# A change to a kernel

A Trainium2 kernel in Tile. Each change is traced through the code before it is run; then its result is given, and at the end why.

## The inputs

From the reference program:

~~~python
D_MODEL = 4096
BATCH = 1
SEQ = 256
DEPTH = 1
PLE_DIM = 256
HEAD_DIM = 128
D_MIX = D_MODEL
D_GDN = D_MIX // 2
D_ATT = D_MIX - D_GDN
GDN_V_HEADS = D_GDN // HEAD_DIM
GDN_K_HEADS = GDN_V_HEADS // 2
GDN_KEY_DIM = GDN_K_HEADS * HEAD_DIM
CONV_WIDTH = 5
CONV_DIM = 2 * GDN_KEY_DIM + D_GDN
GDN_CHUNK = 64
ATT_HEADS = D_ATT // HEAD_DIM
DILATED_PATTERNS = ((128, 1), (512, 4), (2048, 16))
ROPE_THETA = 10000.0
LN_EPS = 1e-5
RMS_EPS = 1e-6
NEG_INF = -1e30
SPLITS = (GDN_KEY_DIM, GDN_KEY_DIM, D_GDN, D_GDN, 2 * GDN_V_HEADS, 2 * GDN_V_HEADS,
          D_ATT, D_ATT, D_ATT, D_ATT)
N_IN = sum(SPLITS)
SPLIT_POINTS = tuple(int(c) for c in np.cumsum(SPLITS)[:-1])
kernel_name = 'hybrid_gdn_dilated_attention_encoder_layer'
_first_inputs = setup_inputs
_narrow_inputs = setup_inputs
~~~

The reference program's inputs, by name, type and shape:

~~~text
x: float32 [1, 256, 4096]
p: float32 [1, 1, 256, 256]
w_in: float32 [1, 4096, 14400]
conv_w: float32 [1, 5, 4096]
a_log: float32 [1, 2, 16]
dt_bias: float32 [1, 2, 16]
gdn_norm_w: float32 [1, 128]
w_out: float32 [1, 4096, 4096]
ln1_g: float32 [1, 4096]
ln1_b: float32 [1, 4096]
w_ple_gate: float32 [1, 4096, 4096]
w_ple_up: float32 [1, 256, 4096]
ln2_g: float32 [1, 4096]
ln2_b: float32 [1, 4096]
~~~

## The kernel

This version passes the check below. Parts that the changes do not touch are left out, as marked.

~~~python
from contextlib import ExitStack
import numpy as np
import concourse.bass as bass
import concourse.tile as tile
from concourse import mybir
F32 = mybir.dt.float32
F32R = mybir.dt.float32r
I32 = mybir.dt.int32
AF = mybir.ActivationFunctionType
ALU = mybir.AluOpType
AX = mybir.AxisListType
PSUM = bass.MemoryType.PSUM
P = 128
SEQ = 256
D = 4096
KT = D // P
NC = 512
KC = 2
NCH = KT // KC
NPAIR = 4
ALPHA = float(2.0 ** 0.25)
ISQ = float(128.0 ** -0.5)
L2_EPS = 1e-6
RMS_EPS = 1e-6
LN_EPS = 1e-5
PACE = 1.1
ZB = 1
def _const_layout():
    off, o = {}, 0
    for name, n in (
        ("ident", 128), ("m1", 256), ("m2", 256), ("lnc", 512), ("cos", 256), ("sin", 256),
        ("up32", 32), ("i32", 32), ("quad", 4), ("one", 2),
    ):
        off[name] = (o, n)
        o += n
    return off, o
COFF, CLEN = _const_layout()
def _constants():
# ... lines 39 to 58 left out
    c["one"] = np.ones((P, 2))
    return np.ascontiguousarray(np.concatenate([np.asarray(c[n], np.float32) for n in COFF], 1))
class Kernel:
    def __init__(self, tc, a, out):
        self.tc, self.nc, self.a, self.out = tc, tc.nc, a, out
        self.fg, self.bg = [], []
    def mmul(self, out, **kw):
        self.tc.keep_in_program_order(self.nc.tensor.matmul(out, **kw))
    def trans(self, out, in_, ident):
        self.tc.keep_in_program_order(self.nc.tensor.transpose(out, in_, ident))
    def slot(self):
        for q in (self.fg, self.bg):
            if not q:
                continue
            q[0][1] -= 1
            while q and q[0][1] <= 0:
                try:
                    q[0][1] = next(q[0][0])
                except StopIteration:
                    q.pop(0)
            if self.fg:
                break
    def later(self, gen, q=None):
        (self.bg if q is None else q).append([gen, 1])
    def drain(self):
        while self.bg or self.fg:
            self.slot()
    def prep(self, place=None):
        if not self.wq:
            return
        src, shape = self.wq.pop(0)
        nc = self.nc
        raw = self.wp.tile([P, KC * NC], F32, tag="raw", name="raw", bufs=3)
        nc.sync.dma_start(raw, src)
        if place is None:
            wh = self.wp.tile([P, KC * NC], F32R, tag="wh", name="wh", bufs=3)
            wl = self.wp.tile([P, KC * NC], F32R, tag="wl", name="wl", bufs=3)
        else:
            wh = self.xp.tile([P, KC * NC], F32R, tag=f"xh{place}", name="wh")
            wl = self.xp.tile([P, KC * NC], F32R, tag=f"xl{place}", name="wl")
        nc.scalar.copy(wh, raw)
        nc.vector.tensor_tensor(wl, raw, wh.bitcast(F32), op=ALU.subtract)
        m = shape[1]
        self.ready.append((wh.rearrange("p (k n) -> p k n", n=m), wl.rearrange("p (k n) -> p k n", n=m)))
    def chunk(self):
        while len(self.ready) < 3 and self.wq:
            self.prep()
        return self.ready.pop(0)
    def mm(self, accs, w, lhs, kts, first, last, ts=(0, 1), n=slice(0, NC)):
        wh, wl = w
        for j, kt in enumerate(kts):
            for t in ts:
                h, l = lhs(kt, t)
                s = first and j == 0
                e = last and j == len(kts) - 1
                self.mmul(accs[t][:, n], lhsT=h, rhs=wh[:, j, n], start=s, stop=False)
                self.mmul(accs[t][:, n], lhsT=h, rhs=wl[:, j, n], start=False, stop=False)
                self.mmul(accs[t][:, n], lhsT=l, rhs=wh[:, j, n], start=False, stop=e)
            self.slot()
    def group(self, lhs, accs=None, chunks=range(NCH), first=True, last=True, hook=None):
        accs = accs or self.accs()
        chunks = list(chunks)
        for c in chunks:
            self.mm(accs, self.chunk(), lhs, [2 * c, 2 * c + 1],
                    first and c == chunks[0], last and c == chunks[-1])
            if hook:
                hook(c)
        return accs
    def accs(self):
        return [self.pa.tile([P, NC], F32, tag="acc", name="acc") for _ in range(2)]
    def ps(self, *dims):
        t = self.pm.tile([P, NC], F32, tag="mx", name="mx")
        if len(dims) == 2:
            return t.rearrange("p (a b) -> p a b", b=dims[1])[:, :dims[0]]
        if len(dims) == 3:
            return t.rearrange("p (a b c) -> p a b c", b=dims[1], c=dims[2])[:, :dims[0]]
        return t
    def split(self, h, l, src):
        self.nc.scalar.copy(h, src)
        self.nc.vector.tensor_tensor(l, src, h.bitcast(F32), op=ALU.subtract)
    def rsqrt(self, x, n, pool, name="rs"):
        nc = self.nc
        tile = lambda k, dt=F32: pool.tile([P, n], dt, tag=name + k, name=name + k, bufs=2)
        hi, y0, t, t2, y1, r = tile("i", I32), tile("y", I32), tile("t"), tile("u"), tile("f"), tile("r")
        V = nc.vector
        V.tensor_scalar(hi, x.bitcast(I32), 1, None, op0=ALU.logical_shift_right)
        V.tensor_scalar(y0, hi, -1.0, float(0x5F3759DF), op0=ALU.mult, op1=ALU.add)
        y = y0.bitcast(F32)
        V.tensor_tensor(t, y, y, op=ALU.mult)
        V.scalar_tensor_tensor(t, t, -0.1875, x, op0=ALU.mult, op1=ALU.mult)
        V.scalar_tensor_tensor(y1, t, 0.5625, y, op0=ALU.add, op1=ALU.mult)
        V.tensor_tensor(t2, y1, y1, op=ALU.mult)
        V.scalar_tensor_tensor(t2, t2, 64.0 / 9, x, op0=ALU.mult, op1=ALU.mult)
        V.scalar_tensor_tensor(t, t2, -10.0 / 3, t2, op0=ALU.add, op1=ALU.mult)
        V.scalar_tensor_tensor(r, t, 5.0, y1, op0=ALU.add, op1=ALU.mult)
        return r
    def cst(self, name, *dims):
        o, n = COFF[name]
        t = self.consts[:, o:o + n]
        if len(dims) == 2:
            return t.rearrange("p (a b) -> p a b", b=dims[1])
        if len(dims) == 3:
            return t.rearrange("p (a b c) -> p a b c", b=dims[1], c=dims[2])
        return t
    def gates(self, acc):
        nc, cp, sp = self.nc, self.cp, self.mp
        tmp = sp.tile([P, 512], F32, tag="th", name="g_tmp", bufs=2)
        ab = tmp[:, 0:128].rearrange("p (a b) -> p a b", a=2)
        abT = sp.tile([64, SEQ], F32, tag="th", name="abT", bufs=2)
# ... lines 168 to 177 left out
        self.g = cp.tile([P, 2, 2, 16], F32, name="g")
        self.beta = cp.tile([P, 2, 2, 16], F32, name="beta")
        g2 = self.g.rearrange("p t d h -> p t (d h)")
        b2 = self.beta.rearrange("p t d h -> p t (d h)")
        V = nc.vector
        nc.scalar.activation(na, vec[:, 32:64], AF.Exp)
        V.tensor_tensor(w[0], ab[:, :, 0:32], vec[:, 0:32].unsqueeze(1).to_broadcast([P, 2, 32]), op=ALU.add)
        V.scalar_tensor_tensor(w[1], w[0], -1.0, w[0], op0=ALU.mult, op1=ALU.max)
        nc.scalar.activation(w[1], w[1], AF.Exp, scale=-1.0)
        V.tensor_scalar(w[2], w[1], 2.0, None, op0=ALU.add)
        V.reciprocal(w[2], w[2])
        V.tensor_tensor(w[1], w[1], w[2], op=ALU.mult)
        V.tensor_tensor(w[2], w[1], w[1], op=ALU.mult)
        V.tensor_scalar(w[3], w[2], 1.0 / 17, 1.0 / 15, op0=ALU.mult, op1=ALU.add)
        for k in (13, 11, 9, 7, 5, 3, 1):
            if k % 4 == 1:
                yield 1
            V.tensor_tensor(w[3], w[3], w[2], op=ALU.mult)
            V.tensor_scalar(w[3], w[3], 1.0 / k, None, op0=ALU.add)
        V.scalar_tensor_tensor(w[3], w[1], 2.0, w[3], op0=ALU.mult, op1=ALU.mult)
        V.scalar_tensor_tensor(w[3], w[0], 0.0, w[3], op0=ALU.max, op1=ALU.add)
        V.scalar_tensor_tensor(g2, w[3], -1.0, na.unsqueeze(1).to_broadcast([P, 2, 32]), op0=ALU.mult, op1=ALU.mult)
        V.tensor_scalar(w[0], ab[:, :, 32:64], -1.0, 80.0, op0=ALU.mult, op1=ALU.min)
        nc.scalar.activation(w[0], w[0], AF.Exp)
        V.tensor_scalar(w[0], w[0], 1.0, None, op0=ALU.add)
        V.reciprocal(b2, w[0])
        self.gh = cp.tile([P, 2, 2, 16], F32R, name="gh")
        self.gl = cp.tile([P, 2, 2, 16], F32R, name="gl")
        self.split(self.gh, self.gl, self.g)
        self.m1r = cp.tile([P, 2, P], F32R, name="m1r")
# ... lines 208 to 211 left out
        for d in range(2):
            a, b = d, 1 - d
            self.mmul(pe[:, d], lhsT=m2[:, d], rhs=self.g[:, b, d], start=True, stop=True)
            self.mmul(pe[:, 2 + d], lhsT=m1[:, d], rhs=self.g[:, a, d], start=True, stop=True)
        self.E = cp.tile([P, 4, 16], F32, name="E")
        self.nEd = cp.tile([P, 2, 16], F32, name="nEd")
# ... lines 218 to 220 left out
    def conv_silu(self, nat, base, i, dst):
# ... lines 222 to 227 left out
        cv = mp.tile([P, 2, SEQ], F32, tag="cv", name="cv", bufs=1)
        ws = [self.convw[:, base + i + c] for c in range(2)]
        for c in range(2):
            nc.scalar.activation(cv[:, c], ps[:, c], AF.Copy, scale=ws[c][:, 2:3])
        for j in (0, 1, 3, 4):
            s = j - 2
            lo, hi = max(0, -s), SEQ - max(0, s)
            for c in range(2):
                nc.vector.scalar_tensor_tensor(
                    cv[:, c, lo:hi], ps[:, c, lo + s:hi + s], ws[c][:, j:j + 1], cv[:, c, lo:hi], op0=ALU.mult, op1=ALU.add)
            yield 1
        th = mp.tile([P, 2, SEQ], F32, tag="th", name="th", bufs=2)
# ... lines 240 to 242 left out
    def gdn_kq(self, st, p, nat):
        nc, mp = self.nc, self.mp
        st.kqT = mp.tile([P, 2, 2, SEQ], F32, tag="kqT", name="kqT", bufs=1)
        for kh in range(2):
            yield from self.conv_silu(nat, p * 8, 2 * kh, st.kqT[:, kh])
        sq = mp.tile([P, 8, P], F32, tag="Q", name="sq", bufs=2)
# ... lines 249 to 254 left out
        S = mp.tile([P, 8], F32, tag="st_S", name="st_S", bufs=2)
# ... lines 256 to 258 left out
        st.vsc = mp.tile([P, 2, 2, 2], F32, tag="st_v", name="st_v", bufs=2)
        nc.vector.scalar_tensor_tensor(st.vsc.rearrange("p a b c -> p (a b c)"), S, 0.5, rs, op0=ALU.mult, op1=ALU.mult)
        r2 = mp.tile([P, 2, 2, 2], F32, tag="st_r2", name="st_r2", bufs=2)
        nc.vector.tensor_tensor(r2.rearrange("p a b c -> p (a b c)"), rs, rs, op=ALU.mult)
        st.rq = mp.tile([P, 2, 2, 2], F32, tag="st_q", name="st_q", bufs=2)
        nc.vector.tensor_scalar(st.rq.rearrange("p a b c -> p (a b c)"), rs, ISQ, None, op0=ALU.mult)
        st.c = mp.tile([P, 2, 2, 4], F32, tag="st_c", name="st_c", bufs=2)
# ... lines 266 to 270 left out
        st.ce = mp.tile([P, 2, 4], F32, tag="st_ce", name="st_ce", bufs=2)
# ... lines 272 to 274 left out
    def gdn_v(self, st, p, nat):
        nc, mp = self.nc, self.mp
        ident = self.cst("ident")
        st.V = mp.tile([P, 2, 4, P], F32, tag="V", name="V", bufs=1)
        for kh in range(2):
            vT = mp.tile([P, 2, SEQ], F32, tag="kqm", name="vT", bufs=2)
# ... lines 281 to 288 left out
    def delta(self, st, p, os_):
        nc, mp = self.nc, self.mp
        m2 = self.cst("m2", 2, P)
        KH = range(2)
# ... lines 293 to 296 left out
        for kh in KH:
            kq = st.kqT[:, kh]
            kx = mp.tile([P, 6, P], F32, tag="kx", name="kx", bufs=2)
            kd.append(kx[:, 0:2])
            ko.append(kx[:, 2:6].rearrange("p (j a) c -> p j a c", a=2))
            kqm.append(mp.tile([P, 2, 2, P], F32, tag="kqm", name="kqm", bufs=2))
# ... lines 303 to 311 left out
        for kh in KH:
            for d in range(2):
                G = mp.tile([P, 2, 2, 2, P], F32R, tag=("X", "Y")[d], name="G", bufs=2)
# ... lines 315 to 321 left out
        F, B, Q = [], [], []
        for kh in KH:
            fb = mp.tile([P, 2, 4, P], F32, tag="fb", name="fb", bufs=2)
# ... lines 325 to 335 left out
        b32 = mp.tile([P, 2, 4, 32], F32, tag="b32", name="b32", bufs=1)
        bs = mp.tile([P, 2, 8, 32], F32, tag="bs", name="bs", bufs=1)
        z = mp.tile([P, 2, 8, 32], F32, tag="z", name="z", bufs=1)
        r = mp.tile([P, 2, 8, 32], F32, tag="r", name="r", bufs=1)
        cr = mp.tile([P, 2, 8, 32], F32, tag="cr", name="cr", bufs=1)
# ... lines 341 to 357 left out
        fill = []
        for kh in KH:
            Q.append(mp.tile([P, 2, 4, P], F32, tag="Q", name="Q", bufs=2))
# ... lines 361 to 377 left out
        X = [mp.tile([P, 4, 2, P], F32, tag="X", name="X", bufs=2) for kh in KH]
        Y = [mp.tile([P, 4, 2, P], F32, tag="Y", name="Y", bufs=2) for kh in KH]
# ... lines 380 to 392 left out
        def runs(x, i):
            v = x[:, i]
            return bass.AP(tensor=v.tensor, offset=v.offset, ap=[list(v.ap[0]), [64, 2], [160, 2], [1, 32]])
        halves = lambda x, i: x[:, i].rearrange("p d (a c) -> p (d a) c", a=2)[:, 0:4:3]
        sub = lambda x, n: x.rearrange("p (a b c) -> p a b c", b=2, c=32) if n == 32 else x.rearrange("p (a c) -> p a c", a=2)
        for n, pick in ((32, runs), (64, halves)):
            S = []
            for kh in KH:
# ... lines 401 to 403 left out
                S.append(mp.tile([P, 4, P], F32, tag="S", name="S", bufs=2))
# ... lines 405 to 426 left out
        DH = [(d, h) for d in range(2) for h in range(2)]
        wa, us = [], []
        for kh in KH:
# ... lines 430 to 432 left out
            wu = mp.tile([P, 2, 2, 2, P], F32, tag="X", name="wu", bufs=2)
# ... lines 434 to 442 left out
        for kh in KH:
# ... lines 444 to 448 left out
            vb.append(mp.tile([P, 2, 2, P], F32, tag="S", name="vb", bufs=2))
# ... lines 450 to 457 left out
        for kh in KH:
# ... lines 459 to 461 left out
            wb.append(mp.tile([P, 2, 2, P], F32, tag="kqm", name="wb", bufs=2))
# ... lines 463 to 474 left out
    def gdn_rest(self, st, p):
        nc, mp = self.nc, self.mp
        ident = self.cst("ident")
        ms = mp.tile([P, 2, 2, 2], F32, tag="ms", name="ms", bufs=2)
        os_ = [mp.tile([P, 2, 2, P], F32, tag=f"o{kh}", name="o", bufs=1) for kh in range(2)]
        yield from self.delta(st, p, os_)
        for kh in range(2):
            sq = mp.tile([P, P], F32, tag="sqo", name="sqo", bufs=2)
# ... lines 483 to 486 left out
        t1 = mp.tile([P, 2, 2, 2], F32, tag="f_t", name="f_t", bufs=1)
        f = mp.tile([P, 2, 2, 2], F32, tag="f_f", name="f_f", bufs=1)
# ... lines 489 to 497 left out
        yt = mp.tile([P, 4, SEQ], F32, tag="yt", name="yt", bufs=1)
# ... lines 499 to 516 left out
    def keep(self, i, yt):
        if i % 4 < 3:
            self.nc.sync.dma_start(self.yd[i], yt.rearrange("p a b -> p (a b)"))
        else:
            self.ylast[i] = yt
    def zgate(self, accs, zs):
        nc = self.nc
        for t in range(2):
            th = self.mp.tile([P, 2 * SEQ], F32, tag="th", name="thz", bufs=2)
            nc.scalar.activation(th, accs[t], AF.Tanh, scale=0.5)
            nc.vector.scalar_tensor_tensor(zs[:, t], th, 1.0, accs[t], op0=ALU.add, op1=ALU.mult)
            yield 1
    def rope(self, accs, dst):
        nc = self.nc
        cos, sin = self.cst("cos", 2, P), self.cst("sin", 2, 2, 64)
        for t in range(2):
            x = accs[t].rearrange("p (h d) -> p h d", d=P)
            d = dst[:, t].rearrange("p (h d) -> p h d", d=P)
            tmp = self.mp.tile([P, 4, P], F32, tag="th", name="rtmp", bufs=2)
            nc.vector.tensor_tensor(d, x, cos[:, t].unsqueeze(1).to_broadcast([P, 4, P]), op=ALU.mult)
            for k in range(2):
                nc.vector.tensor_tensor(
                    tmp[:, :, k * 64:(k + 1) * 64], x[:, :, (1 - k) * 64:(2 - k) * 64],
                    sin[:, t, k].unsqueeze(1).to_broadcast([P, 4, 64]), op=ALU.mult)
            nc.vector.tensor_tensor(d, d, tmp, op=ALU.add)
            yield 2
    def att_T(self, st, nat, name, scale):
        nc = self.nc
        ident = self.cst("ident")
        dst = self.mp.tile([P, 4, SEQ], F32, tag="fb", name=name + "T", bufs=2)
        for hp in range(2):
            ps = self.ps(2, SEQ)
            for c in range(2):
                for t in range(2):
                    h = 2 * hp + c
                    self.trans(ps[:, c, t * P:(t + 1) * P], nat[:, t, h * P:(h + 1) * P], ident)
            nc.scalar.mul(dst[:, 2 * hp:2 * hp + 2], ps, scale)
            yield 1
        setattr(st, name, dst)
    def att_scores(self, st):
# ... lines 557 to 559 left out
        st.pt = []
        st.den = mp.tile([P, 4, 2], F32, tag="den", name="den", bufs=2)
        def scores(h):
            ps = self.ps(2, SEQ)
            for t in range(2):
                self.mmul(ps[:, t], lhsT=st.q[:, h, t * P:(t + 1) * P], rhs=st.k[:, h], start=True, stop=True)
            sm = mp.tile([P, 2, SEQ], F32, tag="S", name="sm", bufs=2)
            nm = mp.tile([P, 2], F32, tag="nm", name="nm", bufs=2)
            nc.vector.tensor_tensor(sm, ps, lnc, op=ALU.add)
            nc.vector.tensor_reduce(nm, sm, axis=AX.X, op=ALU.max, negate=True)
            for t in range(2):
                nc.scalar.activation(sm[:, t], sm[:, t], AF.Exp, bias=nm[:, t:t + 1], accum_out=st.den[:, h, t:t + 1])
            return sm
        sms = []
        for h in range(5):
            if h < 4:
                sms.append(scores(h))
                yield 2
            if h:
# ... lines 579 to 582 left out
                if h % 2:
                    pp = mp.tile([P, 2, 2, SEQ], F32, tag="X", name="pT", bufs=2)
                nc.scalar.copy(pp[:, 1 - h % 2], pt)
                st.pt.append(pp[:, 1 - h % 2])
                yield 1
    def att_av(self, st, b):
# ... lines 589 to 591 left out
        rd = mp.tile([P, 4, 2], F32, tag="rd", name="rd", bufs=2)
        nc.vector.reciprocal(rd, st.den)
        yt = mp.tile([P, 4, SEQ], F32, tag="nat", name="yt", bufs=2)
        for hp in range(2):
# ... lines 596 to 603 left out
            yn = mp.tile([P, 2, 2, P], F32, tag="kqm", name="yn", bufs=2)
# ... lines 605 to 611 left out
            for c in range(2):
                for t in range(2):
                    self.trans(pt[:, c, t * P:(t + 1) * P], yn[:, c, t], ident)
            nc.scalar.mul(yt[:, 2 * hp:2 * hp + 2], pt, 0.5)
            yield 1
        self.keep(4 + b, yt)
    def build(self):
        nc, tc, a = self.nc, self.tc, self.a
        with ExitStack() as ctx:
            self.cp = ctx.enter_context(tc.tile_pool(name="cp", bufs=1))
            self.xp = ctx.enter_context(tc.tile_pool(name="xp", bufs=1))
            dp = ctx.enter_context(tc.tile_pool(name="dp", bufs=1, space=bass.MemoryType.DRAM))
            self.yd = {i: dp.tile([P, 4 * SEQ], F32, name=f"yd{i}") for i in (0, 1, 2, 4, 5, 6)}
            self.ylast = {}
            self.wp = ctx.enter_context(tc.tile_pool(name="wp", bufs=1))
            self.pa = ctx.enter_context(tc.tile_pool(name="pa", bufs=4, space=PSUM))
            self.pm = ctx.enter_context(tc.tile_pool(name="pm", bufs=4, space=PSUM))
            with tc.tile_pool(name="mp", bufs=1) as self.mp:
                self.mixer()
            with tc.tile_pool(name="lp", bufs=1) as self.lp:
                self.tail()
    def xtiles(self):
        h, l = {}, {}
        def new(i):
            h[i] = self.xp.tile([P, 4, SEQ], F32R, tag=f"xh{i}", name=f"xh{i}")
            l[i] = self.xp.tile([P, 4, SEQ], F32R, tag=f"xl{i}", name=f"xl{i}")
        lhs = lambda kt, t: (h[kt // 4][:, kt % 4, t * P:(t + 1) * P], l[kt // 4][:, kt % 4, t * P:(t + 1) * P])
        return h, l, lhs, new
    def mixer(self):
        nc, a = self.nc, self.a
        self.ready = []
        big = lambda name, g, cs=range(NCH): [(a[name][g, c], (KC, NC)) for c in cs]
        self.wq = big("w1", 0) + [(a["wab"][i], (16, 64)) for i in range(2)]
        for g in range(1, 28):
            self.wq += big("w1", g)
        parts = ([0, 1, 2, 3, 4, 5, 8, 9, 10, 11, 12, 13], [6, 7, 14, 15])
        for cs in parts:
            for g in range(2):
                self.wq += big("w2", g, cs)
        for g in range(2, 8):
            self.wq += big("w2", g)
        self.wq += [(a["wup"][g], (KC, NC)) for g in range(4)]
        for g in range(8):
            self.wq += big("w3", g)
            if g < 4:
                self.wq.append((a["wup"][4 + g], (KC, NC)))
        xh, xl, lhs, new = self.xtiles()
        accs = self.accs()
        self.consts = self.cp.tile([P, CLEN], F32, name="consts")
        self.convw = self.cp.tile([P, 32, 5], F32, name="convw")
        self.normw = self.cp.tile([P, 1], F32, name="normw")
        self.lnT = self.cp.tile([P, 2, KT], F32, name="lnT")
        def load_x(i):
            raw = self.mp.tile([P, 2, SEQ], F32, tag="nat", name="xraw", bufs=2)
            nc.sync.dma_start(raw, a["xT"][i])
            if i % 2 == 0:
                new(i // 2)
            r = slice(2 * (i % 2), 2 * (i % 2) + 2)
            self.split(xh[i // 2][:, r], xl[i // 2][:, r], raw)
        for i in range(NCH):
            load_x(i)
            self.prep()
            if i:
                self.mm(accs, self.ready.pop(0), lhs, [2 * i - 2, 2 * i - 1], i == 1, False)
            if i == 8:
                nc.sync.dma_start(self.consts, a["consts"])
                nc.sync.dma_start(self.convw, a["convw"])
                nc.sync.dma_start(self.normw, a["normw"])
                nc.sync.dma_start(self.lnT, a["lnT"])
        self.mm(accs, self.chunk(), lhs, [2 * NCH - 2, 2 * NCH - 1], False, True)
        yh, yl, self.lhs_y, newy = self.xtiles()
        def ysplit(c):
            if c % 2 == 0 and c // 2 - 1 in (0, 1, 2, 4, 5, 6):
                i = c // 2 - 1
                raw = self.wp.tile([P, 4, SEQ], F32, tag="raw", name="yraw", bufs=3)
                nc.sync.dma_start(raw.rearrange("p a b -> p (a b)"), self.yd[i])
                newy(i)
                self.split(yh[i], yl[i], raw)
        class St:
            pass
        for b in range(4):
            st, sa = St(), St()
            for part in range(7):
                if b or part:
                    accs = self.group(lhs, hook=ysplit if (b, part) == (3, 6) else None)
                if part < 2:
                    nat = self.mp.tile([P, 2, NC], F32, tag="nat", name="nat", bufs=2)
                    for t in range(2):
                        nc.scalar.copy(nat[:, t], accs[t])
                    if b == 0 and part == 0:
                        gacc = self.ps()[0:64, 0:SEQ]
                        for c in range(2):
                            wh, wl = self.chunk()
                            for j in range(16):
                                kt = 16 * c + j
                                h, l = xh[kt // 4][:, kt % 4], xl[kt // 4][:, kt % 4]
                                for k, (w, x) in enumerate(((wh, h), (wl, h), (wh, l))):
                                    self.mmul(gacc, lhsT=w[:, j], rhs=x, start=kt + k == 0, stop=kt + k == KT + 1)
                        self.later(self.gates(gacc))
# ... lines 711 to 713 left out
                elif part < 4:
                    nat = self.mp.tile([P, 2, NC], F32, tag="nat", name="nat", bufs=2)
                    self.later(self.rope(accs, nat), self.fg)
                    self.later(self.att_T(sa, nat, "qk"[part - 2], ISQ if part == 2 else 1.0))
                elif part == 4:
                    sa.v = self.mp.tile([P, 2, NC], F32, tag="va", name="va", bufs=1)
# ... lines 720 to 722 left out
                else:
                    zs = self.mp.tile([P, 2, NC], F32, tag="zs", name="zs", bufs=ZB)
                    self.later(self.zgate(accs, zs), self.fg)
                    (st if part == 5 else sa).zs = zs
            self.later(self.att_av(sa, b))
        self.oacc = [self.accs(), self.accs()]
        for g in range(2):
            self.group(self.lhs_y, self.oacc[g], parts[0], True, False)
        self.drain()
        for i in (3, 7):
            newy(i)
            self.split(yh[i], yl[i], self.ylast[i])
    def tail(self):
        nc, a, lp = self.nc, self.a, self.lp
        ident = self.cst("ident")
        y = lp.tile([P, 2, 8, NC], F32, name="y")
        pT = lp.tile([P, 2, SEQ], F32, name="pT_")
        ph = lp.tile([P, 2, SEQ], F32R, name="ph")
        pl = lp.tile([P, 2, SEQ], F32R, name="pl")
        nc.sync.dma_start(pT, a["pT"])
        self.split(ph, pl, pT)
        st1, st2 = ([lp.tile([P, 8, 6], F32, name=f"st{i}_{t}") for t in range(2)] for i in range(2))
        lhs_p = lambda kt, t: (ph[:, kt, t * P:(t + 1) * P], pl[:, kt, t * P:(t + 1) * P])
        ple = []
        def embed():
            g = len(ple)
            accs = [self.ps(), self.ps()]
            self.mm(accs, self.chunk(), lhs_p, [0, 1], True, True)
            pe = lp.tile([P, 2, NC], F32, tag=f"ple{g % 4}", name="ple")
            for t in range(2):
                nc.scalar.mul(pe[:, t], accs[t], 0.5)
            ple.append(pe)
        rows = lp.tile([5, 8, NC], F32R, name="rows")
        sel = lp.tile([5, 2], F32, name="sel")
        nc.sync.dma_start(sel, a["sel"])
        n5 = lp.tile([P, 2, 5], F32R, name="n5")
        for t in range(2):
            nc.scalar.copy(n5[:, t, 3:5], self.cst("one"))
        def mk_rows(g):
            r5 = lp.tile([5, NC], F32, tag="xs", name="r5", bufs=5)
            nc.sync.dma_start(r5, a["rows"][:, g * NC:(g + 1) * NC])
            rh = lp.tile([5, NC], F32R, tag="rh", name="rh", bufs=1)
            rl = lp.tile([5, NC], F32, tag="rl", name="rl", bufs=1)
            nc.scalar.copy(rh, r5)
            nc.vector.tensor_tensor(rl, r5, rh.bitcast(F32), op=ALU.subtract)
            nc.vector.tensor_scalar(rl, rl, sel[:, 0:1], None, op0=ALU.mult)
            nc.vector.scalar_tensor_tensor(rows[:, g], rh.bitcast(F32), sel[:, 1:2], rl, op0=ALU.mult, op1=ALU.add)
        rest = range(NCH - 3, NCH)
        for g in range(8):
            xs = []
            for t in range(2):
                x = lp.tile([P, NC], F32, tag="xs", name="xs", bufs=5)
                nc.sync.dma_start(x, a["x"][t * P:(t + 1) * P, g * NC:(g + 1) * NC])
                xs.append(x)
            def fin(t):
                nc.vector.scalar_tensor_tensor(y[:, t, g], xs[t], ALPHA, accs[t], op0=ALU.mult, op1=ALU.add)
                nc.vector.bn_stats(st1[t][:, g], y[:, t, g])
            if g < 7:
                if g < 2:
                    accs = self.group(self.lhs_y, self.oacc[g], [6, 7, 14, 15], False, True)
                else:
                    accs = self.group(self.lhs_y)
                fin(0)
                fin(1)
                continue
            accs = self.group(self.lhs_y, None, range(NCH - 3), True, False)
            while len(self.ready) < 3:
                self.prep()
            ws = [self.ready.pop(0) for _ in rest]
            norms = []
            for t in range(2):
                for w, c in zip(ws, rest):
                    self.mm(accs, w, self.lhs_y, [2 * c, 2 * c + 1], False, c == NCH - 1, ts=(t,))
                    if t:
                        self.prep()
                fin(t)
                norms.append(self.ln_stats(st1[t], f"l1{t}"))
        hh, hl, lhs, newh = self.xtiles()
        for i in range(8):
            newh(i)
        def norm(g, ts=(0, 1)):
            for t in ts:
                rstd, nmr = norms[t]
                nc.scalar.activation(y[:, t, g], y[:, t, g], AF.Identity, scale=rstd, bias=nmr)
        def norm_T(g):
            for k2 in range(2):
                ps = self.ps(2, SEQ)
                for c in range(2):
                    for t in range(2):
                        j = 2 * k2 + c
                        self.trans(ps[:, c, t * P:(t + 1) * P], y[:, t, g, j * P:(j + 1) * P], ident)
                for c in range(2):
                    j = 2 * k2 + c
                    kt = 4 * g + j
                    gs, bs = self.lnT[:, 0, kt:kt + 1], self.lnT[:, 1, kt:kt + 1]
                    ht = lp.tile([P, NC], F32, tag="th2", name="ht", bufs=4)[:, 0:SEQ]
                    nc.vector.tensor_scalar(ht, ps[:, c], gs, bs, op0=ALU.mult, op1=ALU.add)
                    self.split(hh[g][:, j], hl[g][:, j], ht)
        norm(0)
        embed()
        embed()
        embed()
        norm_T(0)
        norm(1)
        embed()
        norm_T(1)
        norm(2)
        R = 6
        for g in range(8):
            gb = []
            for i in range(3):
                r = lp.tile([P, NC], F32, tag="xs", name=f"gb{i}", bufs=5)
                nc.sync.dma_start(r, a["lnr"][i:i + 1, g * NC:(g + 1) * NC].to_broadcast([P, NC]))
                gb.append(r)
            def resid(t):
                nc.gpsimd.tensor_tensor(y[:, t, g], y[:, t, g], gb[0], op=ALU.mult)
                nc.gpsimd.tensor_tensor(y[:, t, g], y[:, t, g], gb[1], op=ALU.add)
            def fin(t, n=slice(0, NC), st=None):
                th = lp.tile([P, NC], F32, tag="th2", name="th2", bufs=4)[:, n]
                yy = y[:, t, g, n]
                nc.scalar.activation(th, accs[t][:, n], AF.Tanh, scale=0.5)
                nc.vector.scalar_tensor_tensor(th, th, 1.0, ple[g][:, t, n], op0=ALU.add, op1=ALU.mult)
                nc.vector.scalar_tensor_tensor(yy, yy, ALPHA, th, op0=ALU.mult, op1=ALU.add)
                nc.vector.bn_stats(st2[t][:, g] if st is None else st, yy)
            accs = self.accs()
            if g < 7:
                for c in range(NCH):
                    if g == 0 and c % 2 == 0 and 2 + c // 2 < 8:
                        norm_T(2 + c // 2)
                        if 3 + c // 2 < 8:
                            norm(3 + c // 2)
                    self.mm(accs, self.chunk(), lhs, [2 * c, 2 * c + 1], c == 0, c == NCH - 1)
                for t in range(2):
                    resid(t)
                    fin(t)
                if g < 4:
                    embed()
                mk_rows(g)
                for t in range(2):
                    nc.vector.tensor_tensor(y[:, t, g], y[:, t, g], gb[2], op=ALU.mult)
        mk_rows(7)
        for t in range(2):
            resid(t)
        halves = [slice(i * SEQ, (i + 1) * SEQ) for i in range(2)]
        acc1 = [accs[1], self.accs()[0]]
        for c in range(NCH - R):
            w = self.chunk()
            self.mm(accs, w, lhs, [2 * c, 2 * c + 1], c == 0, False, ts=(0,))
            for i in range(2):
                self.mm([None, acc1[i]], w, lhs, [2 * c, 2 * c + 1], c == 0, False, ts=(1,), n=halves[i])
        for i in range(R - len(self.ready)):
            self.prep(None if len(self.ready) < 3 else i)
        rest = range(NCH - R, NCH)
        ws = [self.ready.pop(0) for _ in rest]
        zmul = lambda t: nc.gpsimd.tensor_tensor(y[:, t, 7], y[:, t, 7], gb[2], op=ALU.mult)
        for w, c in zip(ws, rest):
            self.mm(accs, w, lhs, [2 * c, 2 * c + 1], False, c == NCH - 1, ts=(0,))
        fin(0)
        st7 = lp.tile([P, 9, 6], F32, name="st7")
        nc.vector.tensor_copy(st7[:, 0:7], st2[1][:, 0:7])
        lt = [None, None]
        def rows_T(t):
            ps = self.ps()[0:5, 0:P]
            self.trans(ps, n5[:, t].bitcast(F32), ident)
            lt[t] = lp.tile([5, P], F32R, name=f"lt{t}")
            nc.scalar.copy(lt[t], ps)
        def out(t, g):
            q = self.ps()
            self.mmul(q, lhsT=lt[t], rhs=rows[:, g], start=True, stop=True)
            nc.vector.scalar_tensor_tensor(y[:, t, g], y[:, t, g], rs[t], q, op0=ALU.mult, op1=ALU.add)
            nc.sync.dma_start(self.out[t * P:(t + 1) * P, g * NC:(g + 1) * NC], y[:, t, g])
        rs = [self.ln_stats(st2[0], "l20", n5[:, 0])[0], None]
        zmul(0)
        for i in range(2):
            n = halves[i]
            accs[1] = acc1[i]
            for w, c in zip(ws, rest):
                if i and c == NCH - 2:
                    rows_T(0)
                if i and c == NCH - 1:
                    out(0, 0)
                    out(0, 1)
                self.mm(accs, w, lhs, [2 * c, 2 * c + 1], False, c == NCH - 1, ts=(1,), n=n)
            fin(1, n, st7[:, 7 + i])
        rs[1] = self.ln_stats(st7, "l21", n5[:, 1])[0]
        for g in range(2, 8):
            out(0, g)
        zmul(1)
        rows_T(1)
        for g in range(8):
            out(1, g)
    def ln_stats(self, st, name, n5=None):
        nc, lp = self.nc, self.lp
        V = nc.vector
        mv = lp.tile([P, 2], F32, name=name + "m")
        V.bn_aggr(mv, st)
        x = lp.tile([P, 1], F32, name=name + "v")
        V.tensor_scalar(x, mv[:, 1:2], LN_EPS, None, op0=ALU.add)
        rs = self.rsqrt(x, 1, lp, name)
        nmr = lp.tile([P, 1], F32, name=name + "n")
        V.scalar_tensor_tensor(nmr, mv[:, 0:1], -1.0, rs, op0=ALU.mult, op1=ALU.mult)
        if n5 is not None:
            m2, r2 = mv[:, 0:1].to_broadcast([P, 2]), rs.to_broadcast([P, 2])
            V.scalar_tensor_tensor(n5[:, 0:3:2], m2, -1.0, r2, op0=ALU.mult, op1=ALU.mult)
            V.tensor_tensor(n5[:, 1:2], nmr, n5[:, 0:1].bitcast(F32), op=ALU.subtract)
        return rs, nmr
def _tiles(w):
    n = w.shape[1]
    k = w.shape[0] // (KC * P)
    return w.reshape(k, KC, P, n).transpose(0, 2, 1, 3).reshape(k, P, KC * n)
def _arrays(inp):
    f = lambda n: np.asarray(inp[n])
    x = f("x")[0]
    w_in, w_out, w_g = f("w_in")[0], f("w_out")[0], f("w_ple_gate")[0]
    cols = []
    Z = slice
    q0, k0, v0, z0, a0, qb, kb, vb, zb = 0, 1024, 2048, 4096, 6144, 6208, 8256, 10304, 12352
    for b in range(4):
        cols.append([Z(o + (2 * b + j) * P, o + (2 * b + j + 1) * P) for j in range(2) for o in (k0, q0)])
        cols += [[Z(o + b * NC, o + (b + 1) * NC)] for o in (v0, qb, kb, vb, z0, zb)]
    w1 = np.empty((28, NCH, P, KC * NC), np.float32)
    for g, cs in enumerate(cols):
        w1[g] = _tiles(np.concatenate([w_in[:, c] for c in cs], 1))
    w2 = np.empty((8, NCH, P, KC * NC), np.float32)
    w3 = np.empty((8, NCH, P, KC * NC), np.float32)
    wup = np.empty((8, P, KC * NC), np.float32)
    for g in range(8):
        s = slice(g * NC, (g + 1) * NC)
        w2[g] = _tiles(w_out[:, s])
        w3[g] = _tiles(w_g[:, s])
        wup[g] = _tiles(f("w_ple_up")[0][:, s])[0]
    wab = w_in[:, a0:qb].reshape(2, 16, P, 64).transpose(0, 2, 1, 3).reshape(2, P, 1024)
    cw = f("conv_w")[0].T.reshape(32, P, 5)
# ... lines 956 to 960 left out
    arr = {
        "xT": x.T.reshape(16, 2, P, SEQ).transpose(0, 2, 1, 3),
        "x": x,
        "w1": w1, "w2": w2, "w3": w3, "wup": wup, "wab": wab,
        "consts": _constants(),
        "convw": cw,
# ... lines 967 to 969 left out
        "lnr": np.concatenate([f("ln1_g"), f("ln1_b"), f("ln2_g"), f("ln2_b")], 0),
        "rows": np.concatenate([f("ln2_g")] * 3 + [f("ln2_b")] * 2, 0),
        "sel": np.array([[0, 1], [0, 1], [1, 0], [0, 1], [1, 0]], np.float32),
        "pT": f("p")[0, 0].T.reshape(2, P, SEQ).transpose(1, 0, 2),
    }
    return {n: np.ascontiguousarray(v) for n, v in arr.items()}
def kernel(**inputs):
    import concourse.bacc as bacc
    from concourse.bass_utils import run_bass_kernel_spmd as run
    nc = bacc.Bacc("TRN2", target_bir_lowering=False, num_devices=1)
    arrays = _arrays(inputs)
    aps = {
        n: nc.dram_tensor("in_" + n, v.shape, mybir.dt.from_np(v.dtype), kind="ExternalInput").ap()
        for n, v in arrays.items()
    }
    out = nc.dram_tensor("out_y", (SEQ, D), F32, kind="ExternalOutput").ap()
    with tile.TileContext(nc) as tc:
        Kernel(tc, aps, out).build()
    r = run(nc, [{"in_" + n: v for n, v in arrays.items()}], core_ids=[0])
    return r.results[0]["out_y"].reshape(1, SEQ, D)
~~~

## The check

Each version is built for the chip and then run in the instruction-level simulator with its race detector on. The run must end, and the outputs must be finite and agree with the reference within bounds. A version can fail by a data race, a semaphore race, a deadlock, NaN or inf, wrong values, a read of memory that it has not written, or a refusal by the build. The simulator fills memory that was never written with NaN and refuses most reads of bytes that still belong to an earlier tile. Tile gives a tile its slot at its first write; tiles of one tag take their slots in the order in which the code first writes them, while other ready work may be reordered; a deadlock over slots is found when the kernel is built.

## Change 1, to the kernel above

~~~diff
--- before.py
+++ after.py
@@ -1,4 +1,5 @@
 from contextlib import ExitStack
+from functools import partial
 import numpy as np
 import concourse.bass as bass
 import concourse.tile as tile
@@ -765,8 +766,12 @@
             rl = lp.tile([5, NC], F32, tag="rl", name="rl", bufs=1)
             nc.scalar.copy(rh, r5)
             nc.vector.tensor_tensor(rl, r5, rh.bitcast(F32), op=ALU.subtract)
-            nc.vector.tensor_scalar(rl, rl, sel[:, 0:1], None, op0=ALU.mult)
-            nc.vector.scalar_tensor_tensor(rows[:, g], rh.bitcast(F32), sel[:, 1:2], rl, op0=ALU.mult, op1=ALU.add)
+            nc.scalar.mul(r5, rh.bitcast(F32), sel[:, 1:2])
+            nc.vector.scalar_tensor_tensor(rows[:, g], rl, sel[:, 0:1], r5, op0=ALU.mult, op1=ALU.add)
+        todo = []
+        def hook(c):
+            if todo:
+                todo.pop(0)()
         rest = range(NCH - 3, NCH)
         for g in range(8):
             xs = []
@@ -774,18 +779,17 @@
                 x = lp.tile([P, NC], F32, tag="xs", name="xs", bufs=5)
                 nc.sync.dma_start(x, a["x"][t * P:(t + 1) * P, g * NC:(g + 1) * NC])
                 xs.append(x)
-            def fin(t):
+            def fin(t, g=g, xs=xs, accs=None):
                 nc.vector.scalar_tensor_tensor(y[:, t, g], xs[t], ALPHA, accs[t], op0=ALU.mult, op1=ALU.add)
                 nc.vector.bn_stats(st1[t][:, g], y[:, t, g])
             if g < 7:
                 if g < 2:
-                    accs = self.group(self.lhs_y, self.oacc[g], [6, 7, 14, 15], False, True)
+                    accs = self.group(self.lhs_y, self.oacc[g], [6, 7, 14, 15], False, True, hook=hook)
                 else:
-                    accs = self.group(self.lhs_y)
-                fin(0)
-                fin(1)
+                    accs = self.group(self.lhs_y, hook=hook)
+                todo += [partial(fin, t, accs=accs) for t in range(2)]
                 continue
-            accs = self.group(self.lhs_y, None, range(NCH - 3), True, False)
+            accs = self.group(self.lhs_y, None, range(NCH - 3), True, False, hook=hook)
             while len(self.ready) < 3:
                 self.prep()
             ws = [self.ready.pop(0) for _ in rest]
@@ -795,7 +799,7 @@
                     self.mm(accs, w, self.lhs_y, [2 * c, 2 * c + 1], False, c == NCH - 1, ts=(t,))
                     if t:
                         self.prep()
-                fin(t)
+                fin(t, accs=accs)
                 norms.append(self.ln_stats(st1[t], f"l1{t}"))
         hh, hl, lhs, newh = self.xtiles()
         for i in range(8):
@@ -827,24 +831,29 @@
         embed()
         norm_T(1)
         norm(2)
-        R = 6
+        R = 7
         for g in range(8):
             gb = []
             for i in range(3):
                 r = lp.tile([P, NC], F32, tag="xs", name=f"gb{i}", bufs=5)
                 nc.sync.dma_start(r, a["lnr"][i:i + 1, g * NC:(g + 1) * NC].to_broadcast([P, NC]))
                 gb.append(r)
-            def resid(t):
+            def resid(t, g=g, gb=gb):
                 nc.gpsimd.tensor_tensor(y[:, t, g], y[:, t, g], gb[0], op=ALU.mult)
                 nc.gpsimd.tensor_tensor(y[:, t, g], y[:, t, g], gb[1], op=ALU.add)
-            def fin(t, n=slice(0, NC), st=None):
+            def fin(t, n=slice(0, NC), st=None, g=g, accs=None):
                 th = lp.tile([P, NC], F32, tag="th2", name="th2", bufs=4)[:, n]
                 yy = y[:, t, g, n]
                 nc.scalar.activation(th, accs[t][:, n], AF.Tanh, scale=0.5)
                 nc.vector.scalar_tensor_tensor(th, th, 1.0, ple[g][:, t, n], op0=ALU.add, op1=ALU.mult)
                 nc.vector.scalar_tensor_tensor(yy, yy, ALPHA, th, op0=ALU.mult, op1=ALU.add)
                 nc.vector.bn_stats(st2[t][:, g] if st is None else st, yy)
+            def zmul(t, g=g, r=gb[2], e=nc.vector):
+                e.tensor_tensor(y[:, t, g], y[:, t, g], r, op=ALU.mult)
             accs = self.accs()
+            for t in range(2):
+                if g:
+                    resid(t)
             if g < 7:
                 for c in range(NCH):
                     if g == 0 and c % 2 == 0 and 2 + c // 2 < 8:
@@ -852,32 +861,32 @@
                         if 3 + c // 2 < 8:
                             norm(3 + c // 2)
                     self.mm(accs, self.chunk(), lhs, [2 * c, 2 * c + 1], c == 0, c == NCH - 1)
+                    hook(c)
                 for t in range(2):
-                    resid(t)
-                    fin(t)
+                    if not g:
+                        resid(t)
+                todo += [partial(fin, t, accs=accs) for t in range(2)]
                 if g < 4:
-                    embed()
-                mk_rows(g)
-                for t in range(2):
-                    nc.vector.tensor_tensor(y[:, t, g], y[:, t, g], gb[2], op=ALU.mult)
-        mk_rows(7)
-        for t in range(2):
-            resid(t)
+                    todo.append(embed)
+                todo += [partial(mk_rows, g), partial(zmul, 0), partial(zmul, 1)]
         halves = [slice(i * SEQ, (i + 1) * SEQ) for i in range(2)]
         acc1 = [accs[1], self.accs()[0]]
+        todo.append(partial(mk_rows, 7))
         for c in range(NCH - R):
             w = self.chunk()
             self.mm(accs, w, lhs, [2 * c, 2 * c + 1], c == 0, False, ts=(0,))
             for i in range(2):
                 self.mm([None, acc1[i]], w, lhs, [2 * c, 2 * c + 1], c == 0, False, ts=(1,), n=halves[i])
-        for i in range(R - len(self.ready)):
-            self.prep(None if len(self.ready) < 3 else i)
+            hook(c)
+            if c % 2 and c // 2 < R - 3:
+                self.prep(c // 2)
+        while self.wq:
+            self.prep()
         rest = range(NCH - R, NCH)
         ws = [self.ready.pop(0) for _ in rest]
-        zmul = lambda t: nc.gpsimd.tensor_tensor(y[:, t, 7], y[:, t, 7], gb[2], op=ALU.mult)
         for w, c in zip(ws, rest):
             self.mm(accs, w, lhs, [2 * c, 2 * c + 1], False, c == NCH - 1, ts=(0,))
-        fin(0)
+        fin(0, accs=accs)
         st7 = lp.tile([P, 9, 6], F32, name="st7")
         nc.vector.tensor_copy(st7[:, 0:7], st2[1][:, 0:7])
         lt = [None, None]
@@ -892,22 +901,22 @@
             nc.vector.scalar_tensor_tensor(y[:, t, g], y[:, t, g], rs[t], q, op0=ALU.mult, op1=ALU.add)
             nc.sync.dma_start(self.out[t * P:(t + 1) * P, g * NC:(g + 1) * NC], y[:, t, g])
         rs = [self.ln_stats(st2[0], "l20", n5[:, 0])[0], None]
-        zmul(0)
+        zmul(0, e=nc.gpsimd)
         for i in range(2):
             n = halves[i]
             accs[1] = acc1[i]
             for w, c in zip(ws, rest):
-                if i and c == NCH - 2:
+                if i and c == NCH - 4:
                     rows_T(0)
-                if i and c == NCH - 1:
-                    out(0, 0)
-                    out(0, 1)
+                if i and c >= NCH - 3:
+                    out(0, 2 * (c - NCH + 3))
+                    out(0, 2 * (c - NCH + 3) + 1)
                 self.mm(accs, w, lhs, [2 * c, 2 * c + 1], False, c == NCH - 1, ts=(1,), n=n)
-            fin(1, n, st7[:, 7 + i])
+            fin(1, n, st7[:, 7 + i], accs=accs)
         rs[1] = self.ln_stats(st7, "l21", n5[:, 1])[0]
-        for g in range(2, 8):
+        for g in range(6, 8):
             out(0, g)
-        zmul(1)
+        zmul(1, e=nc.gpsimd)
         rows_T(1)
         for g in range(8):
             out(1, g)
~~~

### Trace

1. The hunks in order.
- Import of `partial`.
- `mk_rows`: the selector multiply on `rl` becomes `nc.scalar.mul(r5, ...)` in place in an `xs` tile, followed by one Vector instruction.
- New `todo` list and a `hook` that pops one item.
- First tail loop: `fin` is deferred one group. It touches `acc` banks (4 buffers), `xs` (5 slots) and `st1`.
- `R` goes from 6 to 7.
- Second loop: `resid` for g >= 1 moves to the top; `fin`, `embed`, `mk_rows` and `zmul` go to `todo`.
- Last group: `mk_rows(7)` is queued and `hook(c)` is called per chunk. `prep(c // 2)` runs at odd c into `xh0..xh3` and `xl0..xl3`, then `while self.wq: self.prep()` takes the rest into `wh` and `wl` (3 slots each).
- Final phase: `zmul(..., e=nc.gpsimd)`, `rows_T(0)` at NCH - 4, and six `out(0, .)` calls inside the second half's loop.
- No hunk touches `mixer`, where `self.wq` is filled.

2. `mk_rows`: is `nc.scalar.mul(r5, rh.bitcast(F32), sel[:, 1:2])` legal and equal in value? An ACTIVATE may take a per-partition scale. `r5` is last read by the `rl` subtract, an ordering that Tile tracks. The result is `rl*sel0 + rh*sel1`, as before. `sel` is loaded by DMA ahead of it. Nothing is wrong here.

3. First loop: which `xs` and `acc` tiles are live? While group g runs, two `xs` tiles of g-1 and two of g are held: 4 of 5. g=0 uses `oacc[0]`, with `todo` empty. g=1 has four chunks, and its hooks run both g=0 fins. g=2's `accs()` take the slots of `oacc[0]`; a middle trip, g=4, takes those of g=2, whose fins ran in g=3. In g=7, 13 hooks run the two g=6 fins before `ln_stats` reads `st1`. `partial` and the defaults bind `g`, `xs` and `accs`, so no stale closure remains.

4. Moved `resid`: is `y[:, t, g]` normalised, and already transposed, before Pool changes it? `norm` up to 7 and `norm_T` up to 7 are issued inside g=0 (c=0 to 10), and resid for g >= 1 comes later in the code. For g=0 it still follows the chunk loop and precedes `fin`. `zmul` follows both fins in `todo`. These hold.

5. `xs` in the second loop: `gb[2]` of g-1, three `gb` of g and one `r5` make 5 at most, and `gb[0]`, `gb[1]` end at `resid`. `zmul` of g-1 depends on no `mk_rows` result, so it can go ahead if `r5` waits. This fits.

6. `acc` at g=7: two g=6 tiles, two of `accs`, and `acc1[1]` make five wanted against four. The third write at c=0 needs a g=6 tile released. `fin(0, g=6)` is Scalar and Vector work that follows in the code but waits for no blocked matmul, and it may be taken first. This closes.

7. Which weights does the deferred `embed` take? In `mixer`, `self.wq += big("w3", g)` is followed by `wup[4 + g]` for g < 4. Formerly `embed()` came right after the 16 chunks of g, as the 17th pop. Now g=0 pops 16, `todo` receives `fin, fin, embed, ...`, and g=1 at c=0 calls `self.chunk()`, which returns `wup[4]`. c=1 gets `w3[1][0]`, c=2 gets `w3[1][1]`, and `hook(2)` then runs `embed` with `w3[1][2]`. From c=3 the queue is aligned again. All shapes are equal ([P, 2, 512]), so nothing refuses. The gate of g=1 and `ple[4]` are computed from wrong weights; the same repeats for g=2 to 4. That gives wrong values if the program ever runs.

8. Does the last group's preparation fit its slots? The question is how many `wh` tiles the seven held chunks occupy. `chunk()` fills `ready` to 3 only if it is shorter, then pops, so 2 remain on entry to g=7: w3[7] chunks 0 and 1. By hand:
- c=0: prep 2, pop 0; ready {1,2}.
- c=1: prep 3, pop 1, `prep(0)` places 4; ready {2,3,4}.
- c=2: ready already has 3, so no prep; pop 2; {3,4}.
- c=3: prep 5, pop 3, `prep(1)` places 6.
- c=4: pop 4; {5,6}.
- c=5: prep 7, pop 5, `prep(2)` places 8.
- c=6: pop 6; {7,8}.
- c=7: prep 9, pop 7, `prep(3)` places 10; {8,9,10}.
- c=8: pop 8; {9,10}.

Each placed prep only replaced the one that `chunk()` would have made next. Placed chunks 4, 6 and 8 are consumed within the loop itself.

9. Consequence: chunks 11 to 15 remain in `wq`, and `while self.wq: self.prep()` takes all five with `place` None. `ws` holds 9, 10, 11, 12, 13, 14, 15. Only 10 is in an `xh` tile; 9 and 11 to 15 are six `wh` and six `wl` tiles, against `bufs=3`. The old code had three in `wh` and three placed.

10. Can slots be released in time? 9, 11 and 12 occupy the three slots. The first write of 13's `wh` needs one released. Tile 9 is read in the `ts=(0,)` pass and again for both halves in `for w, c in zip(ws, rest)`, ending at i=1. Tiles 11 and 12 likewise end at i=1. But the `ts=(0,)` pass needs 13 at c=13, before any half begins. `mmul` wraps every matmul in `keep_in_program_order`, so the half passes cannot be pulled ahead. The write of 13 waits for matmuls that stand behind the matmul waiting for 13: a cycle.

11. Is the overwrite of `xh0..xh3` safe? `hh[i]` serves chunks 2i and 2i+1, for both row tiles, and `prep(c // 2)` follows chunk c = 2i+1. `rest` starts at chunk 9, which uses `hh[4]` and above. No fault is found here.

12. Final outputs: `out(0, 0)` to `out(0, 5)` fall at c=13, 14, 15; `out(0, 6)` and `out(0, 7)` come after. `lt[0]` is written by `rows_T(0)` at c=12, and all `todo` items (6 against 9 hooks) have run, `mk_rows(7)` included.

13. Two faults stand. The slot cycle on `wh`/`wl` is certain given the fixed matmul order and is found when the kernel is built; the displaced `wup` chunks would give wrong numbers only in a run. The forecast is that the build reports a deadlock first. The seen lines decide this; the omitted parts of `mixer` do not fill the queue counted here.

Verdict before the run: it deadlocks (chance of passing: 2 in 100).

### Result

The version deadlocked.

~~~text
DeadlockException: Deadlock detected!
Tile wh_16874 (needed by I-16876, InstTensorCopy from kernel.py::100) is waiting for a slot of tag 'wh' (without tag= or offset=, a tile's tag is its name) of pool 'wp' (bufs=3); all of that tag's slots are held by wh_16814, wh_16862, wh_16868.
If the tiles on a line above must be live at the same time, raise bufs= for their tag or give some of them another tag.
  line 995, in kernel: with tile.TileContext(nc) as tc:
~~~

## Trying a fix

Steps 8 to 10 found it: `wh_16874` is chunk 13, and `wh_16814`, `wh_16862`, `wh_16868` are chunks 9, 11, 12. The repair must place four of chunks 9 to 15 in `xh0` to `xh3`. Step 7's displaced `wup` needs the matching queue order too.

~~~diff
--- before.py
+++ after.py
@@ -654,7 +654,8 @@
         self.wq += [(a["wup"][g], (KC, NC)) for g in range(4)]
         for g in range(8):
-            self.wq += big("w3", g)
-            if g < 4:
-                self.wq.append((a["wup"][4 + g], (KC, NC)))
+            self.wq += big("w3", g, range(3))
+            if 0 < g < 5:
+                self.wq.append((a["wup"][3 + g], (KC, NC)))
+            self.wq += big("w3", g, range(3, NCH))
         xh, xl, lhs, new = self.xtiles()
         accs = self.accs()
@@ -879,6 +880,7 @@
                 self.mm([None, acc1[i]], w, lhs, [2 * c, 2 * c + 1], c == 0, False, ts=(1,), n=halves[i])
             hook(c)
-            if c % 2 and c // 2 < R - 3:
-                self.prep(c // 2)
+            if c > NCH - R - 4:
+                self.prep(c - NCH + R + 3)
+        self.prep(3)
         while self.wq:
             self.prep()
~~~

Places 0, 1, 2 now receive chunks 9, 10, 11 after c = 6, 7, 8, and place 3 receives 12. Chunks 13 to 15 fill exactly three `wh` and three `wl` slots. The reused `hh[0]` to `hh[3]` end with chunk 7. Each later `wup` follows three `w3` chunks, where hook 2 runs `embed`. The remaining risk is a fault hidden by the deadlock, chiefly the five `acc` tiles wanted in the last group; it looks modest. Chance of passing: 86 in 100.

The patched version passed the check.

The run confirms that the two patched hunks together build and give right values; neither was run alone, and the patched version was not run on a chip. The patch cures the slot cycle. It gives up the placed preparations at c = 1, 3 and 5, starting at c = 6. By the code they could begin earlier if places were recycled as their chunks are consumed. Four of the held chunks must be placed only while `R` stays 7 and `bufs` stays 3. The chunk numbers given to the tiles are inferred: the message prints none.

## Why change 1 failed

A slot is freed only after the last reader of its tile, and `keep_in_program_order` keeps a later reader behind the matmul that waits. That rule comes from the code and the message. Before the change `R` was 6: after its loop one chunk went to `wh` and the next three to places 1 to 3, so the six held chunks fitted three slots and three places.

The second fault has its own rule, read from the code and not shown by a run of its own: `chunk()` pops by position, so a deferred `embed` needs its `wup` chunk queued at the pop where its hook runs. Before the change that was the 17th pop of the group, where the queue had it.

On a chip. The build stops while the instructions are being ordered, so no program exists and nothing reaches a chip.

The trace in hindsight. Steps 8 to 10 decided it; the recount gives the same {9, 10} left over and six `wh` tiles against three. False: step 1, "the selector multiply on `rl` becomes `nc.scalar.mul(r5, ...)` in place": that call multiplies `rh` by `sel[:, 1:2]` into `r5`, and the multiply on `rl` moves into the Vector instruction, as step 2 has it. Step 7's second fault is real by the code but was never reached in the failing version, which did not build; the patched version queues each `wup` chunk where the deferred `embed` pops. Step 6 leaned on other work being taken first; the patched version leaves those `acc` lines alone, and it builds.

To carry over. When a change lengthens the run of weight chunks that several passes reread, count by hand which pool each held chunk occupies on leaving the loop. A spare buffer spent on a chunk consumed earlier adds no room for the held ones unless the code fills it again with one of them.
